# A change to a kernel

A Trainium2 kernel in raw Bass. Each change is traced through the code before it is run; then its result is given, and at the end why.

## The inputs

From the reference program:

~~~python
D_MODEL = 2048
BATCH = 1
SEQ = 512
DEPTH = 2
N_EVEN = (DEPTH + 1) // 2
N_ODD = DEPTH // 2
RMS_EPS = 1e-6
DA_HEADS = 8
DA_QK_DIM = 64
DA_V_DIM = 2 * DA_QK_DIM
DA_WIDTH = DA_HEADS * DA_V_DIM
DA_QK_WIDTH = DA_HEADS * 2 * DA_QK_DIM
DA_QBLOCK = 128
GD_HEADS = 8
GD_DK = 128
GD_DV = 128
GD_WIDTH = GD_HEADS * GD_DV
GD_QKV = 2 * GD_HEADS * GD_DK + GD_WIDTH
GD_CONV = 4
GD_CHUNK = 64
EVEN_MIX = DA_WIDTH + GD_WIDTH
EV_A_END = 2 * DA_QK_WIDTH + 2 * DA_WIDTH
EV_SPLITS = (DA_QK_WIDTH, 2 * DA_QK_WIDTH, 2 * DA_QK_WIDTH + DA_WIDTH, EV_A_END, EV_A_END + GD_QKV, EV_A_END + GD_QKV + GD_WIDTH, EV_A_END + GD_QKV + GD_WIDTH + GD_HEADS)
EVEN_IN = EV_A_END + GD_QKV + GD_WIDTH + 2 * GD_HEADS
SW_HEADS = 32
SW_KV_HEADS = 4
SW_GROUP = SW_HEADS // SW_KV_HEADS
SW_HEAD_DIM = 64
SW_WIDTH = SW_HEADS * SW_HEAD_DIM
SW_KV_WIDTH = SW_KV_HEADS * SW_HEAD_DIM
SW_WINDOW = 128
ODD_SPLITS = (SW_WIDTH, SW_WIDTH + SW_KV_WIDTH, SW_WIDTH + 2 * SW_KV_WIDTH)
def setup_inputs(seed: int = 0) -> dict:
    key = jax.random.key(seed)
    ks = jax.random.split(key, 21)
    f32 = jnp.float32
    d = D_MODEL
    def nrm(k, shape, s):
        return jax.random.normal(k, shape, f32) * s
    dt = jnp.exp(jax.random.uniform(ks[14], (N_EVEN, GD_HEADS), f32, math.log(1e-3), math.log(1e-1)))
    return {
        'x': nrm(ks[0], (BATCH, SEQ, d), 1.0),
        'c': nrm(ks[1], (BATCH, d), 1.0),
        'norm_w': 1.0 + nrm(ks[2], (DEPTH, d), 0.02),
        'ada_w': nrm(ks[3], (DEPTH, d, 3 * d), 0.5 * d ** -0.5),
        'ada_b': nrm(ks[4], (DEPTH, 3 * d), 0.02),
        'ev_w_in': nrm(ks[5], (N_EVEN, d, EVEN_IN), d ** -0.5),
        'ev_w_out': nrm(ks[6], (N_EVEN, EVEN_MIX, d), EVEN_MIX ** -0.5),
        'ev_lam_q1': nrm(ks[7], (N_EVEN, DA_QK_DIM), 0.1),
        'ev_lam_k1': nrm(ks[8], (N_EVEN, DA_QK_DIM), 0.1),
        'ev_lam_q2': nrm(ks[9], (N_EVEN, DA_QK_DIM), 0.1),
        'ev_lam_k2': nrm(ks[10], (N_EVEN, DA_QK_DIM), 0.1),
        'ev_diff_norm': 1.0 + nrm(ks[11], (N_EVEN, DA_V_DIM), 0.02),
        'ev_conv_w': nrm(ks[12], (N_EVEN, GD_CONV, GD_QKV), GD_CONV ** -0.5),
        'ev_A_log': jnp.log(jax.random.uniform(ks[13], (N_EVEN, GD_HEADS), f32, 1.0, 16.0)),
        'ev_dt_bias': dt + jnp.log(-jnp.expm1(-dt)),
        'ev_delta_norm': 1.0 + nrm(ks[15], (N_EVEN, GD_DV), 0.02),
        'od_w_in': nrm(ks[16], (N_ODD, d, ODD_IN), d ** -0.5),
        'od_w_out': nrm(ks[17], (N_ODD, SW_WIDTH, d), SW_WIDTH ** -0.5),
        'od_sinks': nrm(ks[18], (N_ODD, SW_HEADS), 0.5),
        'final_norm_w': 1.0 + nrm(ks[19], (d,), 0.02),
    }
def setup_inputs(seed=0):
    import zlib
    import numpy as np
    out = dict(_drawn_inputs(seed))
    spreads = {}
    factors = {'norm_w': 8.0,
     'ada_b': 3.316,
     'ev_lam_q1': 64.0,
     'ev_lam_k1': 64.0,
     'ev_lam_q2': 8.0,
     'ev_lam_k2': 8.0,
     'ev_diff_norm': 8.0,
     'ev_A_log': 3.03,
     'ev_delta_norm': 8.0,
     'od_sinks': 64.0,
     'final_norm_w': 8.382}
    for name, (base, spread) in spreads.items():
        noise = np.random.default_rng([zlib.crc32(name.encode()), seed]).standard_normal(out[name].shape)
        drawn = base * np.exp(spread * noise) if base else spread * noise
        out[name] = jnp.asarray(drawn.astype(out[name].dtype))
    for name, factor in factors.items():
        out[name] = (out[name] * factor).astype(out[name].dtype)
    return out
~~~

## The kernel

This version passes the check below. Parts that the changes do not touch are left out, as marked.

~~~python
from contextlib import ExitStack
import numpy as np
import concourse.bass as bass
from concourse import mybir
F32 = mybir.dt.float32
F32R = mybir.dt.float32r
ALU = mybir.AluOpType
ACT = mybir.ActivationFunctionType
AX = mybir.AxisListType.X
P = 128
D = 2048
T = 512
KC = D // P
# ... lines 14 to 18 left out
NH0 = 8
NC0 = 8
SEC0 = [5, 4, 6, 7, 0, 1, 2, 3]
N_EARLY = 6
# ... lines 23 to 28 left out
SPARE = {(0, 0): 1}
DIRECT = (2, 6, 10, 14)
ADDED = [k for k in range(KC) if k not in DIRECT]
STREAM0 = [(h, c) for h in range(NH0) for c in range(NC0) if not (c == 3 and h < N_EARLY)]
AT0 = {hc: n for n, hc in enumerate(STREAM0)}
NG1 = 4
GH = 8
SLOTS = 8
# ... lines 37 to 77 left out
def build(nc, t, debug=None):
    ctx = ExitStack()
    with ctx:
        def sb(name, shape, dt=F32, where=ctx):
            return where.enter_context(nc.sbuf_tensor(name, shape, dt))
        def sem(name):
            return ctx.enter_context(nc.semaphore(name))
        mov_hi = sb("mov_hi", [P, KC * T], F32R)
        mov_lo = sb("mov_lo", [P, KC * T], F32R)
        res = sb("res", [P, KC * T])
# ... lines 88 to 91 left out
        ones = sb("ones", [P, P])[:]
        ADA_W = 512
        ada_t = sb("ada_t", [P, 4 * ADA_W])
        ada_acc = sb("ada_acc", [P, ADA_W])
        params = sb("params", [P, PARAM_W])
        cols, conv_w, ada_b, dtb, alog, sink = [params[:, a:a + w] for a, w in PARAM_AT.values()]
        mod = sb("mod", [P, 96])
        modA = sb("modA", [P, 32])
        silu_c = sb("silu_c", [P, KC])
# ... lines 101 to 208 left out
        SA0, SA1, TR, OA, GO, GW = bank[2:8]
# ... lines 210 to 216 left out
        tanh_c = sem("tanh_c")
# ... lines 218 to 225 left out
        hn_ok = sem("hn_ok")
# ... lines 227 to 236 left out
        ada_col = sem("ada_col")
# ... lines 238 to 245 stand in the diff
        proj = sem("proj")
# ... lines 247 to 253 left out
        gates_ok = sem("gates_ok")
# ... lines 255 to 315 left out
        dy_ok = sem("dy_ok")
# ... lines 317 to 334 left out
        t1_ok = sem("t1_ok")
# ... lines 336 to 351 left out
        def wait(eng, s, v):
            if v > 0:
                eng.wait_ge(s, v)
# ... lines 355 to 360 left out
                self.eng.wait_ge(self.sem, self.n)
# ... lines 362 to 368 stand in the diff
        EW = 2 * NB_E * P
# ... lines 370 to 382 left out
        Q = [slice(32 * q, 32 * q + 32) for q in range(4)]
# ... lines 384 to 399 left out
        C_NORM, C_FIN, C_DIFF, C_DELTA = 16, 48, 64, 65
        LATE = [k for k in range(KC) if k % NH0 < NH0 - 1] + [KC - 1, NH0 - 1]
        DA_S, DA_B, DA_C, DA_T = (0, 0, 0, 13), (0, 5, 8, 13), (4, 7, 12, 15), (8, 8, 13, 18)
# ... lines 403 to 409 stand in the diff
        SCAN = ((None, 59, 61), (63, 65, 67), (68, 70, 72), (73, 75, 77))
# ... lines 411 to 414 left out
        L1_T = [[(16 * w + 17, 16 * w + 20) for w in range(4)] for g in range(NG1)]
        L1_V = [[16 * w + 25 for w in range(3)] + [73] for g in range(NG1)]
        L1_T[-1][3], L1_V[-1][3] = (66, 67), 69
        KV_SPLIT = {4: 3}
# ... lines 419 to 425 stand in the diff
            return {s: left.get(s, []) + own.get(s, []) for s in {*left, *own}}
# ... lines 427 to 432 left out
        IN_BASE = 16 * len(SPARE)
# ... lines 434 to 441 left out
        def _(sp):
            sp.dma_start(params[:], t["params"]).then_inc(in_par, 16)
            for q in range(4):
                sp.dma_start(res[:, q * 4 * T:(q + 1) * 4 * T], t["x_t"][q]).then_inc(in_x[q], 16)
            def load_w(it, m, n0):
                if it * m + n0 < 2:
                    sp.wait_ge(wle_ok, 7 + n0)
                wait(sp, w_lo_ok, it * (4 * m) + 4 * (n0 - 1))
                sp.dma_start(w_raw[w_ring(n0)][:], w_pack[bass.ds(it * m + n0, 1), :, :].rearrange("a p c -> (a p) c"))\
                    .then_inc(in_w[w_ring(n0)], 16)
            def first_ada(n, q):
                (e, h), before = PIECES[n], LAST_PIECE.get(PIECES[n][0] - 1, -1)
                if e > 0 and q in UNITS[before]:
                    sp.wait_ge(ada_p_used, P_USED[before] + UNITS[before].index(q) + 1)
# ... lines 456 to 459 left out
            def early_w(e):
                wait(sp, wle_ok, e - 1)
# ... lines 462 to 481 left out
            load_w(0, 0, 1)
# ... lines 483 to 495 stand in the diff
                        sp.wait_ge(g_spilled, 16)
# ... lines 497 to 501 left out
            def out_loads(i, n0, nxt, xr_, base):
                for c in range(2):
                    wait(sp, res_ok, i * 2 + (base + c - 1))
                    n = 2 * i + c
                    sp.dma_start(xr_[c][:, 0:T], x_spill[n] if base else t["x_t"][n // 4, :, n % 4 * T:n % 4 * T + T])\
# ... lines 507 to 523 stand in the diff
            for i in range(6):
# ... lines 525 to 538 left out
            def group_loads(g):
                for c in range(1, 9):
                    if c == 2:
                        wait(sp, s1_ok, g * GH)
                        for r in range(2):
# ... lines 544 to 550 stand in the diff
            sp.wait_ge(spilled, 16 * 16)
            load_w(0, 2, N_OUT1 + 1)
            load_w(0, 2, N_OUT1 + 2)
            sp.wait_ge(y1_ok, 4 * NG1)
# ... lines 555 to 569 left out
        def _(pe):
# ... lines 571 to 594 left out
            def ada_products(n, q):
                if q == UNITS[n][0]:
                    wait(pe, ada_col_out, n)
                pe.wait_ge(*in_piece(n, q))
                for j in range(4):
                    kk = 4 * q + j
# ... lines 601 to 609 left out
            def early(e, part):
                kk, k = part // 2, 2 * e + part // 2
# ... lines 612 to 625 left out
            for i, k in enumerate(DIRECT):
                pe.wait_ge(sq_ok, k + 1)
                mm(OA, ones, hh[i % 2][:], start=(i == 0), stop=False).then_inc(ss_d, 1)
# ... lines 629 to 632 left out
            mm(OA, ones, sqx[:], start=False, stop=True).then_inc(ss_k, 1)
# ... lines 634 to 734 left out
            def inverse_u(h, l):
                settle()
                pe.wait_ge(w_ok[l], h + 1)
                blocks(SA0, lambda q, i, c: Y[Q[q], c], lambda q, i, c: XX[Q[q], 1, c]).then_inc(u_ok[l], 1)
            def last_y(h):
                settle()
                pe.wait_ge(xlast_ok, h + 1)
                for i in range(TT):
                    for q in (0, 2):
                        c = slice(32 * i, 32 * i + 32)
                        ins = mm(SA0[Q[q + 1], c], MT[Q[q], i, 32:64], XX[Q[q], 0, c], start=True, stop=True,
                                 tile_position=(32 * q, 32 * q + 32))
                ins.then_inc(y_ok, 1)
            def last_z(h):
                settle()
                pe.wait_ge(yev_ok, h + 1)
                for i in range(TT):
                    c = slice(32 * i, 32 * i + 32)
                    for q in (0, 2):
                        mm(SA1[Q[q], P + 32 * i:P + 32 * i + 32], Y[Q[q + 1], c], XX[Q[q + 1], 1, c], start=True, stop=True,
                           tile_position=(32 * q + 32, 32 * q))
# ... lines 756 to 780 left out
            def solve(h, c):
                if c == 0:
                    settle()
                    wait(pe, gy_ok, h)
# ... lines 785 to 804 left out
            def scores(h, b):
                if b == 0:
                    pe.wait_ge(aqk_ok, h * 2 + 2)
                    pe.wait_ge(off_ok[3], h + 1)
                elif b == 2 and h < NH0 - 1:
                    pe.wait_ge(vtok_ok, h + 1)
                    if h == 0:
                        pe.wait_ge(gates_ok, 2)
                    wait(pe, dy_ok, h)
                elif b > 1 or h == NH0 - 1:
                    pe.wait_ge(da_t, h * 8 + 2 * b)
                    if h < NH0 - 1:
                        pe.wait_ge(ATev_ok, h * 4 + 2)
                E, a = P * (b + 1), DA_S_AT[b] if h < NH0 - 1 else 0
                for m, dst in enumerate(DA_BANKS[b] if h < NH0 - 1 else (SA0, SA1)):
                    mm(dst[:, a:a + E], aq[R[m], b * P:b * P + P], ak[R[m], 0:E], start=True, stop=True).then_inc(sc_ok, 1)
            def turn(h, b):
# ... lines 822 to 828 left out
                    ins = nc.tensor.transpose((SA0 if b < 2 and h < NH0 - 1 else TR)[:, j:j + P], plane(h, b)[0][0][:, j:j + P], ident)
# ... lines 830 to 855 stand in the diff
                        if slot is not None and slot // (8 * SLOTS) == first // (8 * SLOTS):
                            st.setdefault(slot - first, []).append(lambda c=c, product=product: product(h, c))
            def tail_stages(h):
                st = {}
                scan_stages(h, st, 8 * SLOTS)
                for b in range(TT):
                    last = h == NH0 - 1
# ... lines 863 to 870 stand in the diff
                st = {24: [g_rows] if h == 0 else [],
                      22: [lambda: k_tokens(h)], 26: [lambda: kk_products(h)],
# ... lines 873 to 880 stand in the diff
                        st.setdefault(slot, []).append(lambda l=l, product=product: product(h, l))
                st.setdefault(INV[3][0], []).append(lambda: last_y(h))
                st.setdefault(INV[3][1], []).append(lambda: last_z(h))
                return st
            def head(h, before=None):
# ... lines 886 to 890 left out
                    st.update({8: [gates_turn], 18: [gates_sums]})
# ... lines 892 to 898 stand in the diff
                    p = proj_part(h, s)
                    if p is not None:
                        n = AT0[h, 0] + p // SLOTS
# ... lines 902 to 914 left out
                              first=KC, order=LATE)
# ... lines 916 to 923 stand in the diff
                for c in range(2):
                    if first:
                        proj_slot(n0 + c, 2, i, SLOTS - 1, first=KC, order=LATE)
# ... lines 927 to 934 stand in the diff
            out_chunks(0, N_OUT0, 0, True, False, osq)
# ... lines 936 to 970 left out
            def scores1(g, w):
# ... lines 972 to 975 left out
                wait(pe, t1_ok, 16 * g + 4 * w)
                wait(pe, ev1_ok, g * GH + 2 * w)
                for n in range(4):
                    for half_ in range(2):
                        q0, k0 = n * P + 64 * half_, n % 2 * 256 + 64 * half_
                        for r in range(2):
                            ins = mm(SC1[n // 2][r][R[half_], k0:k0 + 192], q1[R[r], w * T + q0:w * T + q0 + 64],
                                     kcur[R[r], q0:q0 + 192], start=True, stop=True, tile_position=(64 * r, 64 * half_))
                    if n % 2 == 1:
                        ins.then_inc(s1_ok, 1)
# ... lines 986 to 993 stand in the diff
                    ins = nc.tensor.transpose((TR, OA)[u % 2][:, n * P:n * P + P], pr[u % 2][:, n * P:n * P + P], ident)
                ins.then_inc(tr1_ok, 1)
            def values1(g, w):
# ... lines 997 to 1007 left out
                for n in range(1, 4):
                    for half_, out in enumerate((GO, TR)):
                        q0 = n * P + 64 * half_
                        for r in range(2):
# ... lines 1012 to 1020 stand in the diff
                    st.setdefault(L1_T[g][w][0], []).append(lambda w=w: turn1(g, 2 * w))
# ... lines 1022 to 1028 stand in the diff
                for s in range(8 * SLOTS):
                    for f in st.get(s, []):
# ... lines 1031 to 1095 left out
        def _(act):
            f = nc.scalar.activation
            step = Chain(act, a_step)
            def split_hi(n0, m, it, q):
                r = w_ring(n0)
                if q == 0:
# ... lines 1102 to 1104 left out
                    wait(act, proj, it * m + (n0 - 1))
# ... lines 1106 to 1108 left out
            f(silu_c[:], cols[:, 0:KC], ACT.Tanh, scale=0.5).then_inc(tanh_c, 1)
            nc.scalar.preload_act_table_set("natural_log_exp_and_others")
            for k in range(KC):
                if k in DIRECT:
                    buf = hh[DIRECT.index(k) % 2]
                    wait(act, ss_d, DIRECT.index(k) - 1)
                else:
                    buf = added_buf(ADDED.index(k))
                    wait(act, sqx_ok, ADDED.index(k) - 3)
                if k % 4 == 0:
                    act.wait_ge(in_x[k // 4], 16)
                f(buf[:], res[:, k * T:k * T + T], ACT.Square).then_inc(sq_ok, 1)
# ... lines 1121 to 1123 left out
            def affine(k, A, B, buf):
                act.wait_ge(hn_ok, k + 1)
# ... lines 1126 to 1128 left out
            rstd(rstd0[:], OA, 1.0 / D).then_inc(rstd_ok, 1)
            def early_hi(e):
                act.wait_ge(in_w[e % 2], 16 * (e // 2 + 1))
                wait(act, proj_e, e - 1)
# ... lines 1133 to 1145 left out
            f(ba_f[:], PJ[0], ACT.Copy).then_inc(ba_sb, 1)
            act.wait_ge(lo_ok, KC)
# ... lines 1148 to 1153 stand in the diff
                step(f(g_tmp[1][:], g_tmp[1][:], ACT.Exp))
                f(g_tmp[1][:], g_tmp[1][:], ACT.Ln, bias=1.0).then_inc(gsteps_a, 1)
            def gates_b():
# ... lines 1157 to 1159 left out
                f(egl[:].rearrange("p t h -> p (t h)"), OA[:, 96:128], ACT.Exp).then_inc(gsteps_a, 1)
# ... lines 1161 to 1166 left out
            def conv_tanh(h, i):
# ... lines 1168 to 1170 left out
                f((tmpK, tmpQ, tmpK)[i][:], (kbuf[h % 2], cq, cv)[i][:], ACT.Tanh, scale=0.5).then_inc(tanh_ok, 1)
            def q_square(h):
                act.wait_ge(silu_ok, silu_n(h, "q"))
                wait(act, osum_ok, h)
# ... lines 1175 to 1182 left out
            def z_tanh(h, c):
# ... lines 1184 to 1186 left out
                f(tmpK[:], PJ[w_ring(n0)], ACT.Tanh, scale=0.5).then_inc(tanh_ok, 1)
            def aqk_out(h, i):
                n0 = AT0[h, 4 + i]
                act.wait_ge(proj, n0 + 1)
                f((aq, ak)[i][:], PJ[w_ring(n0)], ACT.Copy, scale=(0.125, 1.0)[i]).then_inc(aqk_ok, 1)
# ... lines 1192 to 1208 left out
            def y_copy(h):
                act.wait_ge(y_ok, h * 3 + 3)
                f(Y[Q[1], :], SA0[Q[1], 0:P], ACT.Copy)
                f(Y[Q[3], :], SA0[Q[3], 0:P], ACT.Copy).then_inc(yev_ok, 1)
# ... lines 1213 to 1215 left out
            def new_values(h, c):
                act.wait_ge(U_ok, h * 4 + c + 1)
                f(vnew[:], GW[:, 2 * P:3 * P], ACT.Copy, scale=khalf[:, c:c + 1]).then_inc(vn_ok, 1)
# ... lines 1219 to 1225 left out
            def exps(h, b):
                E = plane_cols(h, b)
                pb, s_ = plane(h, b)
                for m in range(2):
                    act.wait_ge(da_m, h * 8 + (2 * b + m + 1))
                    f(pb[m][:, E], pb[m][:, E], ACT.Exp, scale=-1.0, bias=s_[:, m:m + 1],
                      accum_out=s_[:, 2 + m:3 + m]).then_inc(da_p, 1)
# ... lines 1233 to 1242 left out
            def att_square(h):
                act.wait_ge(pv_ok, h + 1)
                f(pa[1][:], OA, ACT.Square).then_inc(dsq_ok, 1)
# ... lines 1246 to 1250 left out
            def norm_rstd(h):
                act.wait_ge(slo_ok, h * 2 + 2)
                for n, (buf, out, bias, ready) in enumerate(((tA, SA0, OEPS, grn_ok), (pa[1], SA1, LEPS, drn_ok))):
                    act.wait_ge(sums_ok, h * 2 + n + 1)
                    step(f(buf[:], out, ACT.Ln, scale=1.0 / P, bias=small[:, bias:bias + 1]))
                    f(buf[:], buf[:], ACT.Exp, scale=-0.5).then_inc(ready, 1)
            def tail_stages(h):
                st = {}
                for b in range(TT):
                    last = h == NH0 - 1
# ... lines 1261 to 1358 left out
            for k in range(KC):
                act.wait_ge(hn_ok, KC + k + 1)
                f(mov_hi[:, k * T:k * T + T], (h1 + osq)[k % 4][:], ACT.Identity, bias=mod[:, 48 + k:48 + k + 1]).then_inc(hi_ok, 1)
# ... lines 1362 to 1372 left out
            def z1_tanh(g, w):
# ... lines 1374 to 1377 left out
                f(u1[:], PJ[w_ring(n0)], ACT.Tanh, scale=0.5).then_inc(th1_ok, 1)
            def q1_copy(g, w):
                n0 = N_L1 + 2 * w
                act.wait_ge(proj, g * 8 + (n0 + 1))
                f(q1[:, w * T:w * T + T], PJ[w_ring(n0)], ACT.Copy, scale=0.125).then_inc(q1_ok, 1)
            def exps1(g, u):
                act.wait_ge(m1_ok, g * GH + u + 1)
                for n in range(4):
                    f(pr[u % 2][:, n * P:n * P + P], pr[u % 2][:, n * P:n * P + P], ACT.Exp,
                      scale=-1.0, bias=st1[u % 2][:, n:n + 1], accum_out=st1[u % 2][:, 4 + n:5 + n])
# ... lines 1388 to 1412 left out
            def split_y1(ks):
                for k in ks:
                    act.wait_ge(y1_ok, k + 1)
                    f(mov_hi[:, k * T:k * T + T], res[:, k * T:k * T + T], ACT.Copy).then_inc(hi_ok, 1)
# ... lines 1417 to 1423 left out
            def final_scale(i, c):
                n = 2 * i + c
                if n < N_POOL:
                    act.wait_ge(osq_ok, KC + n + 1)
                    f(res[:, n * T:n * T + T], res[:, n * T:n * T + T], ACT.Copy,
                      scale=cols[:, C_FIN + n:C_FIN + n + 1]).then_inc(fsc_ok, 1)
# ... lines 1430 to 1435 left out
            for p, (t0, t1) in enumerate(PARTS):
                for c in range(2):
# ... lines 1438 to 1441 left out
                    f(osq2[c][:, t0:t1], res[:, k * T + t0:k * T + t1], ACT.Square).then_inc(sq_part, 1)
                act.wait_ge(oss_ok, p + 2)
                step(f(rs2[0][:, t0:t1], (TR, OA)[p][:, t0:t1], ACT.Ln, scale=1.0 / D, bias=EPS))
                f(GO[:, t0:t1], rs2[0][:, t0:t1], ACT.Exp, scale=-0.5).then_inc(frs_ok[0], 1)
                f(rs2[1][:, t0:t1], rs2[0][:, t0:t1], ACT.Exp, scale=-0.5).then_inc(frs_ok[1], 1)
        @block.vector
        def _(dve):
# ... lines 1449 to 1459 left out
            dve.wait_ge(tanh_c, 1)
# ... lines 1461 to 1484 stand in the diff
                V.tensor_tensor((hh + sq)[k % 4][:], res[:, k * T:k * T + T], rstd0[:], ALU.mult).then_inc(hn_ok, 1)
# ... lines 1486 to 1489 left out
            def norm1(k):
                if k >= 4:
                    dve.wait_ge(lo_ok, 2 * KC + k - 3)
                V.scalar_tensor_tensor(out=(h1 + osq)[k % 4][:], in0=res[:, k * T:k * T + T], scalar=modA[:, KC + k:KC + k + 1],
                                       in1=rstd1[:], op0=ALU.mult, op1=ALU.mult).then_inc(hn_ok, 1)
            def split_lo1(k):
                dve.wait_ge(hi_ok, 2 * KC + k + 1)
                V.scalar_tensor_tensor(out=mov_lo[:, k * T:k * T + T], in0=(h1 + osq)[k % 4][:], scalar=mod[:, 48 + k:48 + k + 1],
                                       in1=mov_hi[:, k * T:k * T + T].bitcast(F32), op0=ALU.add, op1=ALU.subtract).then_inc(lo_ok, 1)
            ada_acc_of = lambda e: (ada_acc, ada_row)[e % 2][:]
            def early_ada(n, q):
                e, acc = PIECES[n][0], ada_acc_of(PIECES[n][0])[:, piece_cols(n)]
                if q == 0:
                    dve.wait_ge(silu_c_ok, 1)
                    wait(dve, ada_col, LAST_PIECE.get(e - 2, -1) + 1)
# ... lines 1505 to 1517 left out
            for m, k in enumerate(ADDED):
                if m > 0:
                    dve.wait_ge(sq_ok, k + 1)
                    wait(dve, sqx_ok, m - 1)
                    V.tensor_tensor(sqx[:], sqx[:], added_buf(m)[:], ALU.add).then_inc(sqx_ok, 1)
            def lam_sums():
# ... lines 1524 to 1526 left out
                V.tensor_reduce(small[:, 8:10], lamp[:].rearrange("p (a c) -> p a c", a=2), AX, ALU.add).then_inc(gsteps, 1)
# ... lines 1528 to 1549 left out
            for n, (e, h) in enumerate(PIECES):
# ... lines 1551 to 1557 left out
                if UNITS[n][0] == 0:
                    wait(dve, ada_col, LAST_PIECE.get(e - 2, -1) + 1)
                    V.tensor_copy(acc, GW[:, piece_cols(n)]).then_inc(ada_row_ok, 1)
                else:
                    dve.wait_ge(ade_used, D_USED[n + 1])
                    V.tensor_tensor(acc, GW[:, piece_cols(n)], acc, ALU.add).then_inc(ada_row_ok, 1)
# ... lines 1564 to 1567 left out
                V.scalar_tensor_tensor(out=modA[:, k2], in0=mod[:, KC + ks[0]:KC + ks[-1] + 1], scalar=1.0,
                                       in1=cols[:, C_NORM + ks[0]:C_NORM + ks[-1] + 1],
                                       op0=ALU.add, op1=ALU.mult).then_inc(modA_ok, 1)
# ... lines 1571 to 1725 left out
            def inverse_level(h, l):
# ... lines 1727 to 1744 left out
                else:
# ... lines 1746 to 1748 left out
                    V.tensor_scalar(tile4(X64[:])[Q[1], :, 0:32], tile4(SA1[Q[1], 0:P]), -1.0, None, ALU.mult).then_inc(xfin_ok, 1)
# ... lines 1750 to 1752 left out
            def right_side(h, c):
                dve.wait_ge(ws_ok, h * 3 + c)
                r = rhs[:, c * P:c * P + P]
                V.scalar_tensor_tensor(out=r, in0=GW[:, 0:P], scalar=c_kg[:, c, h:h + 1], in1=r,
                                       op0=ALU.mult, op1=ALU.add).then_inc(rhs_ok, 1)
            def new_state(h, c):
# ... lines 1759 to 1762 left out
                V.scalar_tensor_tensor(out=S[:], in0=S[:], scalar=egl[:, c, h:h + 1],
                                       in1=GW[:, P:2 * P], op0=ALU.mult, op1=ALU.add).then_inc(S_ok, 1)
# ... lines 1765 to 1782 left out
            def combine(h, b):
# ... lines 1784 to 1789 left out
                V.scalar_tensor_tensor(out=pb[0][:, E], in0=pb[1][:, E], scalar=s_[:, 7:8], in1=pb[0][:, E],
                                       op0=ALU.mult, op1=ALU.add).then_inc(da_a, 1)
# ... lines 1792 to 1797 left out
            def tail_stages(h):
                st = {}
                scan_stages(h, st, 8 * SLOTS)
# ... lines 1801 to 1808 stand in the diff
                st.setdefault(LAST_VALUES if last else 19, []).insert(0, lambda: sums_in(h))
                st.setdefault(LAST_VALUES + 1 if last else 21, []).append(lambda: sums_lo(h))
                st.setdefault(29, []).append(lambda: gated(h, OA, pa[1], WSUB, 0, drn_ok, dy_ok))
# ... lines 1812 to 1831 left out
            def head(h, before=None):
# ... lines 1833 to 1836 left out
                else:
                    for slot, stage in ((9, gates_a), (12, gates_b), (19, gates_c), (21, gates_d)):
                        st[slot] = [stage] + st.get(slot, [])
# ... lines 1840 to 1847 stand in the diff
                        split_y(1)
                    p = proj_part(h, s)
                    if p is not None and p % 2 == 1:
                        split_lo(AT0[h, 0] + p // SLOTS + 1, 0, 0, p % SLOTS // 2)
# ... lines 1852 to 1858 stand in the diff
                    split_y(5)
            head(0)
# ... lines 1861 to 1874 stand in the diff
                if s in LAST_W:
                    split_lo(N_OUT0 + 1, 0, 0, LAST_W.index(s))
            split_y(KC - 2)
            split_y(KC - 1)
            def add_square(n, base, osq_):
                seen = (KC - 2) * (base // KC)
                dve.wait_ge(osq_ok, base + n + 1)
# ... lines 1882 to 1884 left out
                V.tensor_tensor(acc[:], acc[:], osq_[n % 2][:], ALU.add).then_inc(acc_ok, 1)
            def out_chunks(i, n0, base, xr_, xbase, gate, osq_, last_n=False, after=None, split=False):
                for c in range(2):
                    for q in range(4):
                        if not (last_n and c == 1) and not (split and c == 0):
                            split_lo(n0 + c + 1, 2, i, q)
# ... lines 1891 to 1901 stand in the diff
                                           scalar=mod[:, bass.ds(i * 2 + (gate + c), 1)], in1=xr_[c][:, 0:T],
                                           op0=ALU.mult, op1=ALU.add).then_inc(res_ok, 1)
                    if after is not None:
                        after(i, c)
            out_chunks(0, N_OUT0, 0, xr, 0, 32, osq, split=True)
# ... lines 1907 to 1923 stand in the diff
                if k >= 1:
# ... lines 1925 to 1938 left out
            def z1_silu(g, c):
                dve.wait_ge(th1_ok, g * 4 + c + 1)
                V.scalar_tensor_tensor(out=res[:, bass.ds(g * (4 * T) + c * T, T)], in0=u1[:], scalar=1.0,
                                       in1=PJ[w_ring(N_L1 + 2 * c + 1)], op0=ALU.add, op1=ALU.mult).then_inc(z1_ok, 1)
            blk = lambda ap: ap.rearrange("p (n c) -> p n c", n=4)
            def biased1(g, w, hf):
                dve.wait_ge(s1_ok, 8 * g + 2 * w + hf + 1)
                for r in range(2):
                    if g + w + hf > 0:
                        dve.wait_ge(mn1_ok, 16 * g + 4 * w + 2 * hf - 1 + r)
                    V.scalar_tensor_tensor(out=both[r][:], in0=dist1[:, hf * 512:hf * 512 + 512],
                                           scalar=con("slope1")[:, g * GH + 2 * w + r:g * GH + 2 * w + r + 1],
                                           in1=SC1[hf][r], op0=ALU.mult, op1=ALU.subtract).then_inc(t1_ok, 1)
                if hf == 0:
                    wait(dve, tr1_ok, GH * g + 2 * w)
                for r in range(2):
                    dve.wait_ge(t1_ok, 16 * g + 4 * w + 2 * hf + r + 1)
# ... lines 1956 to 1992 left out
            def group_stages(g):
                st = {14: [lambda: v_group(g)]}
                for w in range(4):
# ... lines 1996 to 1998 left out
                    st.setdefault(16 * w + 9, []).append(lambda w=w: biased1(g, w, 0))
                    st.setdefault(16 * w + 10, []).append(lambda w=w: biased1(g, w, 1))
                    st.setdefault(16 * w + 11, []).append(lambda w=w: maxima1(g, w, 0))
# ... lines 2002 to 2008 stand in the diff
                for s in range(8 * SLOTS):
# ... lines 2010 to 2016 left out
                    if g == NG1 - 1 and s == 8 * SLOTS - 1:
# ... lines 2018 to 2025 stand in the diff
                    dve.wait_ge(hi_ok, 3 * KC + k + 1)
                    V.tensor_tensor(mov_lo[:, k * T:k * T + T], res[:, k * T:k * T + T],
# ... lines 2028 to 2033 left out
            normalize1(NG1 - 1, 7)
            split_y1(range(6, 8))
# ... lines 2036 to 2042 stand in the diff
            split_y1(range(12, 14))
            split_lo(N_OUT1 + 1, 0, 0, 3)
# ... lines 2045 to 2051 stand in the diff
            for q in range(4):
                split_lo(N_OUT1 + KC - 1, 0, 0, q)
            add_square(KC - 3, KC, osq2)
            for p, (t0, t1) in enumerate(PARTS):
                for c in range(2):
                    k = KC - 2 + c
                    dve.wait_ge(part_ok, 2 * p + c + 1)
                    dve.wait_ge(in_xr[c], 16 * 16 + IN_BASE)
                    V.scalar_tensor_tensor(out=res[:, k * T + t0:k * T + t1], in0=PJ[w_ring(N_OUT1 + k)][:, t0:t1],
                                           scalar=mod[:, 80 + k:80 + k + 1], in1=xr2[c][:, t0:t1],
                                           op0=ALU.mult, op1=ALU.add).then_inc(res_part, 1)
# ... lines 2063 to 2081 left out
    return np.ascontiguousarray(np.concatenate(parts, axis=1)), np.ascontiguousarray(np.concatenate(lam, axis=1))
def turned_tokens(x):
    return np.ascontiguousarray(np.asarray(x, np.float32)[0].T.reshape(4, 4, P, T).transpose(0, 2, 1, 3)).reshape(4, P, 4 * T)
def packed_weights(w_in0, w_out0, w_in1, w_out1):
# ... lines 2086 to 2091 left out
    for n, (w, at) in enumerate(cols):
        out[n] = w[:, at:at + P].reshape(KC, P, P).transpose(1, 0, 2)
    first = np.empty((8, P, 2, NB_E, P), np.float32)
    for b, at in enumerate([8208 - P] + [SEC0[3] * 1024 + h * P for h in range(N_EARLY)]):
        first[:, :, :, b, :] = w_in0[:, at:at + P].reshape(8, 2, P, P).transpose(0, 2, 1, 3)
# ... lines 2097 to 2103 stand in the diff
    return first.reshape(32, P, 2048), np.ascontiguousarray(late).reshape(16 * 8, P, 1024)
def turned_back(out):
    halves = [out[:, KC * a:KC * b].reshape(P, KC, b - a).transpose(2, 1, 0).reshape(b - a, D) for a, b in ((0, 256), (256, 512))]
    return np.ascontiguousarray(np.concatenate(halves, axis=0))[None]
def kernel(**inputs):
    import concourse.bacc as _bacc
    from concourse.bass_utils import run_bass_kernel_spmd as _run
    nc = _bacc.Bacc("TRN2", target_bir_lowering=False, num_devices=1)
    arrays = {"x_t": turned_tokens(inputs["x"])}
# ... lines 2113 to 2118 stand in the diff
    build(nc, t)
    r = _run(nc, [{f"in_{name}": a for name, a in arrays.items()}], core_ids=[0])
    return turned_back(r.results[0]["out_0"])
~~~

## The check

Each version is built for the chip and then run in the instruction-level simulator with its race detector on. The run must end, and the outputs must be finite and agree with the reference within bounds. A version can fail by a data race, a semaphore race, a deadlock, NaN or inf, wrong values, a read of memory that it has not written, or a refusal by the build. The simulator fills memory that was never written with NaN and refuses most reads of bytes that still belong to an earlier tile. The race detector takes semaphore waits and drains, with what follows from them, as order. Queue order serves between TensorE's matmuls and transposes, except in the row-tile case below; on another engine it does not order a compute instruction's write after an earlier compute instruction's read, whatever the distance. It also counts as data races, when nothing orders them, two engines on one PSUM bank and 32-partition quadrant, reads included; two matmuls from different row tiles of one tiling mode into one bank and quadrant; and two Pool instructions in which different Q7 cores both read or both write the same 16 partitions, the cores being counted from each operand's start partition. A wait on an engine's compute instruction covers its earlier compute instructions. Most reads of SBUF or PSUM bytes last written under another tensor's name are refused, padding included.

## Change 1, to the kernel above

~~~diff
--- before.py
+++ after.py
@@ -238,8 +238,7 @@
         ada_col_out = sem("ada_col_out")
         in_ada = [sem(f"in_ada{i}") for i in range(2)]
         ada_used = sem("ada_used")
-        ada_sum = sem("ada_sum")
-        ada_out = sem("ada_out")
+        in_row = sem("in_row")
         in_w = [sem(f"in_w{i}") for i in range(2)]
         w_hi_ok = sem("w_hi_ok")
         w_lo_ok = sem("w_lo_ok")
@@ -362,7 +361,9 @@
         QEPS = P * EPS ** 0.5
         N_POOL = 5
         ADA_AT = [32 + 4 * b for b in (0, 1, 2, 3, 8, 9, 10, 11, 4, 5, 6, 7, 12, 13, 14, 15)]
-        B_OUT0, B_L1 = NH0, NH0 + 4
+        N_LATE, LATE_FROM, LATE_SLOTS = 128, 6, 5 * 8 * SLOTS - 14
+        late_slot = [LATE_FROM + p * LATE_SLOTS // N_LATE for p in range(N_LATE)]
+        c_row, c_tanh = res[:, 4 * T:8 * T], res[:, 0:4 * T]
         OUT_D, OUT_P = [(5, 7), (7, 9), (9, 11), (11, 13), (13, 16)], [(0, 1), (1, 2), (2, 3), (3, 4), (4, 5)]
         N_OUT0 = len(STREAM0)
         N_KV, N_L1, N_OUT1 = N_OUT0 + KC, N_OUT0 + KC + 4, N_OUT0 + KC + 36
@@ -403,7 +404,6 @@
         LAST_S, LAST_C, LAST_T = (-2, 0, 3, 4), (0, 2, 4, 6), (2, 4, 7, 8)
         LAST_HI, LAST_LO = {1: 3, 4: 4, 6: 5, 8: 6}, {1: 3, 4: 4, 7: 5, 9: 6}
         LAST_W = (0, 3, 5, 7)
-        LAST_ADA = 10
         DA_S_AT = (0, P, 0, 0)
         DA_BANKS = ((SA0, SA1), (SA0, SA1), (OA[:, P:4 * P], TR), (SA0, SA1))
         SLOT_VALUES, LAST_VALUES, LAST_SUMS = 19, 9, 11
@@ -419,7 +419,6 @@
         SC1 = ((SA0, SA1), (GW, OA))
         TAIL1 = [((0, 0), (0, 1))] + [((1, n), (0, n + 2)) for n in range(5)] + [((1, 5),)]
         SPLIT1 = [range(4, 6), range(6, 8), range(8, 10), range(10, 12), range(12, 14), range(14, 15), range(15, 16)]
-        L1_ADA = (2, 4, 5, 6)
         def merged(own, before):
             left = {s - 8 * SLOTS: fs for s, fs in before.items() if s >= 8 * SLOTS}
             own = {s: fs for s, fs in own.items() if s < 8 * SLOTS}
@@ -483,13 +482,19 @@
             sp.wait_ge(ada_p_used, P_USED[-1])
             sp.wait_ge(ade_used, D_USED[-1])
             def ada_pair(n):
-                wait(sp, ada_used, 2 * n - 2)
+                wait(sp, ada_used, n - 1)
                 sp.dma_start(ada_t[:, n % 2 * 2 * ADA_W:(n % 2 + 1) * 2 * ADA_W], ada_late[n]).then_inc(in_ada[n % 2], 16)
+            sp.wait_ge(hn_ok, KC)
+            sp.dma_start(c_row, t["c_row"]).then_inc(in_row, 16)
+            for n in range(2):
+                ada_pair(n)
             def head_loads(h):
                 for c in range(NC0):
                     if (h, c) in AT0 and not (c == 0 and h == 0):
                         load_w(0, 0, AT0[h, c] + 1)
-                    ada_pair(8 * h + c)
+                    for n in range(2, N_LATE):
+                        if late_slot[n - 2] // SLOTS == h * NC0 + c - 2:
+                            ada_pair(n)
                     if c == 3 and h == 0:
                         sp.wait_ge(grow_ok, 1)
                         sp.dma_start(g_spill[:, :], kd[0:NH0, :]).then_inc(g_spilled, 16)
@@ -507,17 +512,12 @@
                         .then_inc(in_xr[c], 16)
                     if n > 0 and (nxt or n < KC - 2):
                         load_w(i, 2, n0 + c + 2)
-                    if not base and n > 0:
-                        ada_pair(8 * B_OUT0 + 2 * n)
-                        ada_pair(8 * B_OUT0 + 2 * n + 1)
             def out_stores(i):
                 for c in range(2):
                     sp.wait_ge(res_ok, i * 2 + (c + 1))
                     sp.dma_start(x_spill[bass.ds(i * 2 + c, 1), :, :].rearrange("a p t -> (a p) t"),
                                  res[:, bass.ds(i * (2 * T) + c * T, T)]).then_inc(spilled, 16)
             load_w(0, 2, N_OUT0 + 1)
-            for n in range(2):
-                ada_pair(8 * B_OUT0 + n)
             load_w(0, 2, N_OUT0 + 2)
             sp.wait_ge(dy_ok, NH0)
             out_loads(0, N_OUT0, True, xr, 0)
@@ -544,7 +544,6 @@
                             sp.dma_start(kcur[R[r], P:P + T],
                                          k_spill[bass.ds(g * 64, 64), :]).then_inc(in_kv, 16)
                     load_w(g, 8, N_L1 + c)
-                    ada_pair(8 * (B_L1 + g) + c - 1)
             group_loads(0)
             for g in range(1, NG1):
                 group_loads(g)
@@ -830,26 +829,12 @@
                 ins.then_inc(at_ok, 1)
             def values(h):
                 pe.wait_ge(ATev_ok, h * 4 + 4)
-                pe.wait_ge(ada_out, h + 1)
+                wait(pe, dy_ok, h)
                 for b in range(TT):
                     for j in range(b + 1):
                         a = (b * (b + 1) // 2 + j) * P
                         ins = mm(OA[:, b * P:b * P + P], vtok[:, j, :], AT[:, a:a + P], start=(j == 0), stop=(j == b))
                 ins.then_inc(pv_ok, 1)
-            def ada_stage(b, out):
-                pe.wait_ge(ada_used, 16 * (b + 1))
-                wait(pe, ada_out, b)
-                for j in range(4):
-                    for q in range(4):
-                        ins = mm(out[Q[q], j:j + 1], ada_acc[:, j * P + 32 * q:j * P + 32 * q + 32], ones[:, 0:1], start=True, stop=True,
-                                 tile_position=(0, 32 * q))
-                ins.then_inc(ada_sum, 1)
-            def head_ada(h):
-                if h == 0:
-                    pe.wait_ge(gates_ok, 2)
-                else:
-                    pe.wait_ge(dy_ok, h)
-                ada_stage(h, OA)
             def scan_stages(h, st, first):
                 for c, slots in enumerate(LAST_SCAN if h == NH0 - 1 else SCAN):
                     for slot, product in zip(slots, (scan_a, solve, scan_b)):
@@ -863,8 +848,6 @@
                     if not last or b > 0:
                         st.setdefault((LAST_S if last else DA_S)[b], []).append(lambda b=b: scores(h, b))
                     st.setdefault((LAST_T if last else DA_T)[b], []).append(lambda b=b: turn(h, b))
-                if not last:
-                    st[0].append(lambda: head_ada(h))
                 st.setdefault(LAST_VALUES if last else SLOT_VALUES, []).append(lambda: values(h))
                 return st
             def head_stages(h):
@@ -873,8 +856,6 @@
                       48: [lambda: v_tokens(h)],
                       I0 + 22: [lambda: across_y(h)], I0 + 24: [lambda: across_z(h)],
                       60: [lambda: av_tokens(h)]}
-                if h == NH0 - 1:
-                    st[62] = [lambda: head_ada(h)]
                 scan_stages(h, st, 0)
                 for l in (1, 2):
                     for slot, product in zip(INV[l], (inverse_y, inverse_z, inverse_u)):
@@ -892,7 +873,7 @@
                 if before is not None:
                     st[23] = [lambda: norm_sums(before)]
                 if h == NH0 - 1:
-                    st[8 * SLOTS + LAST_S[0]].append(lambda: scores(h, 0))
+                    st.setdefault(8 * SLOTS + LAST_S[0], []).append(lambda: scores(h, 0))
                 for s in range(NC0 * SLOTS):
                     for f in st.get(s, []):
                         f()
@@ -916,8 +897,6 @@
             def row_sums(stage, osq_):
                 pe.wait_ge(acc_ok, (KC - 2) * (stage + 1))
                 mm(TR, ones, (sqa0, sqa1)[stage][:], start=True, stop=False)
-                if stage == 0:
-                    ada_stage(B_OUT0 + 3, OA)
                 pe.wait_ge(osq_ok, KC * (stage + 1))
                 mm(TR, ones, osq_[1][:], start=False, stop=True).then_inc(oss_ok, 1)
             def out_chunks(i, n0, base, first, last, osq_):
@@ -927,8 +906,6 @@
                     else:
                         for s in range(SLOTS):
                             proj_slot(n0 + c, 2, i, s, (res_ok, i * 2 + (base + c - 1)))
-                            if s == 1 and c == 0 and i % 2 == 0:
-                                ada_stage(B_OUT0 + i // 2 - 1, OA)
                 if last:
                     row_sums(0, osq_)
             pe.wait_ge(dy_ok, NH0)
@@ -986,8 +963,6 @@
             def turn1(g, u):
                 pe.wait_ge(r1_ok, g * GH + u + 1)
                 wait(pe, ev1_ok, g * GH + u - 1)
-                if u == 7:
-                    pe.wait_ge(ada_out, B_L1 + g + 1)
                 if u % 2 == 0:
                     wait(pe, y1_ok, g * 4 + u // 2)
                 for n in range(4):
@@ -1012,9 +987,6 @@
                             ins = mm(out[R[r], n * 64:n * 64 + 64], vcur[R[half_], n - 1, :], prT[r][R[half_], T + q0:T + q0 + 64],
                                      start=False, stop=(n == 3), tile_position=(64 * half_, 64 * r))
                 ins.then_inc(pv1_ok, 1)
-            def ada1(g):
-                pe.wait_ge(t1_ok, 16 * g + 16)
-                ada_stage(B_L1 + g, OA)
             def group_stages(g):
                 st = {}
                 for w in range(4):
@@ -1022,7 +994,6 @@
                     st.setdefault(L1_T[g][w][1], []).append(lambda w=w: turn1(g, 2 * w + 1))
                     st.setdefault(L1_V[g][w], []).append(lambda w=w: values1(g, w))
                     st.setdefault(16 * w + 9, []).append(lambda w=w: scores1(g, w))
-                st[L1_T[g][3][0]].append(lambda: ada1(g))
                 return st
             def group(g, before=None):
                 st = merged(group_stages(g), group_stages(before) if before is not None else {66: [v_second]})
@@ -1148,6 +1119,8 @@
             for h, (buf, bank_) in enumerate(zip(hh + sq + [sqx, rstd0], (PJ[1], SA0, SA1, TR, GO, OA))):
                 act.wait_ge(proj_e, 9 + h)
                 f(buf[:], bank_, ACT.Tanh, scale=0.5).then_inc(tanh_ok, 1)
+            act.wait_ge(in_row, 16)
+            f(c_tanh, c_row, ACT.Tanh, scale=0.5).then_inc(tanh_c, 1)
             def gates_a():
                 act.wait_ge(gsteps, 2)
                 f(g_tmp[0][:], ba_t[:, :, 0:8], ACT.Tanh, scale=0.5)
@@ -1461,24 +1434,13 @@
             step(V.scalar_tensor_tensor(out=silu_c[:], in0=silu_c[:], scalar=1.0, in1=cols[:, 0:KC],
                                         op0=ALU.add, op1=ALU.mult))
             V.tensor_scalar(silu_c[:], silu_c[:], 0.5, None, ALU.mult).then_inc(silu_c_ok, 1)
-            def ada_tile(kk):
-                w, c = ada_t[:, kk % 4 * ADA_W:(kk % 4 + 1) * ADA_W], silu_c[:, kk:kk + 1]
-                if kk == 0:
-                    ins = V.tensor_scalar(ada_acc[:], w, c, None, ALU.mult)
-                else:
-                    ins = V.scalar_tensor_tensor(out=ada_acc[:], in0=w, scalar=c, in1=ada_acc[:], op0=ALU.mult, op1=ALU.add)
-                ins.then_inc(ada_used, 1)
-            def ada_next(b, kk):
-                dve.wait_ge(in_ada[kk // 2 % 2], IN_BASE + 64 * b + 16 * (kk // 4 + 1))
-                if kk > 0:
-                    dve.wait_ge(ada_used, 16 * b + kk)
-                else:
-                    wait(dve, ada_sum, b)
-                ada_tile(kk)
-            def ada_finish(b, out):
-                dve.wait_ge(ada_sum, b + 1)
-                c = slice(ADA_AT[b], ADA_AT[b] + 4)
-                V.tensor_tensor(mod[:, c], out[:, 0:4], ada_b[:, c], ALU.add).then_inc(ada_out, 1)
+            def ada_piece(p):
+                w, at = ada_t[:, p % 2 * 1024:p % 2 * 1024 + 1024], ADA_AT[p // 8] + p // 2 % 4
+                dve.wait_ge(in_ada[p % 2], IN_BASE + 16 * (p // 2 + 1))
+                wait(dve, ada_used, p)
+                V.tensor_tensor_reduce(out=w, in0=w, in1=c_row[:, p % 2 * 1024:p % 2 * 1024 + 1024], scale=0.5,
+                                       scalar=(mod if p % 2 else ada_b)[:, at:at + 1], op0=ALU.mult, op1=ALU.add,
+                                       accum_out=mod[:, at:at + 1]).then_inc(ada_used, 1)
             def norm0(k):
                 if k >= 4:
                     dve.wait_ge(lo_ok, k - 3)
@@ -1801,8 +1763,6 @@
                 last = h == NH0 - 1
                 for b in range(1 if last else 0, TT):
                     st.setdefault((LAST_S if last else DA_B)[b], []).append(lambda b=b: biased(h, b))
-                if not last:
-                    st[0].append(lambda: ada_finish(h, OA))
                 for b in range(TT):
                     st.setdefault((LAST_C if last else DA_C)[b], []).append(lambda b=b: combine(h, b))
                 st.setdefault(25, []).append(lambda: gated(h, GO, tA, WDN, NH0, grn_ok, gy_ok))
@@ -1840,8 +1800,12 @@
                 for s in range(NC0 * SLOTS):
                     for g in st.get(s, []):
                         g()
-                    if s % 4 == 0:
-                        ada_next(h, s // 4)
+                    if h == 0 and s == 4:
+                        dve.wait_ge(tanh_c, 2)
+                        step(V.scalar_tensor_tensor(out=c_row, in0=c_tanh, scalar=1.0, in1=c_row, op0=ALU.add, op1=ALU.mult))
+                    for p in range(N_LATE):
+                        if late_slot[p] == h * NC0 * SLOTS + s:
+                            ada_piece(p)
                     if h == NH0 - 1 and s == 8 * SLOTS - 2:
                         biased(h, 0)
                         split_y(0)
@@ -1852,7 +1816,6 @@
                 if h == NH0 - 1:
                     split_y(2)
                     split_y(3)
-                    ada_finish(h, OA)
                 z_silu(h, 7)
                 if h == NH0 - 1:
                     split_y(4)
@@ -1861,14 +1824,9 @@
             for h in range(1, NH0):
                 head(h, h - 1)
             tail = tail_stages(NH0 - 1)
-            def ada_four(n):
-                for kk in range(n % 4 * 4, n % 4 * 4 + 4):
-                    ada_next(B_OUT0 + n // 4, kk)
             for s in range(max(tail) + 1):
                 for g in tail.get(s, []):
                     g()
-                if s == LAST_ADA:
-                    ada_four(0)
                 if s in LAST_LO:
                     split_y(2 * LAST_LO[s])
                     split_y(2 * LAST_LO[s] + 1)
@@ -1891,11 +1849,6 @@
                     if 2 * i + c >= 2:
                         add_square(2 * i + c - 1, base, osq_)
                     n = 2 * i + c
-                    if base == 0:
-                        if n % 4 == 0 and n > 0:
-                            ada_finish(B_OUT0 + n // 4 - 1, OA)
-                        if n > 0:
-                            ada_four(n)
                     dve.wait_ge(proj, i * 2 + (n0 + c + 1))
                     dve.wait_ge(in_xr[c], i * 16 + (xbase + 16) + IN_BASE)
                     V.scalar_tensor_tensor(out=res[:, bass.ds(i * (2 * T) + c * T, T)], in0=PJ[w_ring(n0 + c)],
@@ -1907,17 +1860,16 @@
             for i in range(6):
                 out_chunks(i + 1, N_OUT0, 0, xr, 0, 32, osq)
             out_chunks(7, N_OUT0, 0, xr, 0, 32, osq)
+            dve.wait_ge(ada_used, N_LATE)
             V.scalar_tensor_tensor(out=modA[:, KC:2 * KC], in0=mod[:, 64:80], scalar=1.0,
                                    in1=cols[:, C_NORM + KC:C_NORM + 2 * KC], op0=ALU.add, op1=ALU.mult)\
                 .then_inc(modA_ok, 1)
             V.memset(kcur[:, 0:P], 0.0)
             split_lo(N_KV + 1, 0, 0, 0)
-            ada_finish(B_OUT0 + 3, OA)
             for q in (1, 2):
                 split_lo(N_KV + 1, 0, 0, q)
             dve.wait_ge(rstd_ok, 2)
             dve.wait_ge(modA_ok, len(PIECES) + 1)
-            dve.wait_ge(ada_out, B_OUT0 + 4)
             for k in range(KC + 1):
                 if k < KC:
                     norm1(k)
@@ -2002,7 +1954,6 @@
                     st.setdefault(16 * w + 12, []).append(lambda w=w: maxima1(g, w, 1))
                     st.setdefault(16 * w + 15, []).append(lambda w=w: normalize1(g, 2 * w))
                     st.setdefault(16 * w + 16, []).append(lambda w=w: normalize1(g, 2 * w + 1))
-                st[L1_T[g][3][0]].append(lambda: ada_finish(B_L1 + g, OA))
                 return st
             def group(g, before=None):
                 st = merged(group_stages(g), group_stages(before) if before is not None else {66: [v_second]})
@@ -2018,8 +1969,6 @@
                         split_y1(range(2, 4))
                     elif s % 2 == 1:
                         split_lo(N_L1 + s // SLOTS + 1, 8, g, s % SLOTS // 2)
-                    if s % 16 in L1_ADA:
-                        ada_next(B_L1 + g, s // 16 * 4 + L1_ADA.index(s % 16))
                 z1_silu(g, 3)
             def split_y1(ks):
                 for k in ks:
@@ -2036,7 +1985,6 @@
             split_lo(N_OUT1 + 1, 0, 0, 1)
             split_y1(range(8, 10))
             turn1_parts(NG1 - 1, 6)
-            ada_finish(B_L1 + NG1 - 1, OA)
             split_lo(N_OUT1 + 1, 0, 0, 2)
             split_y1(range(10, 12))
             turn1_parts(NG1 - 1, 7)
@@ -2045,7 +1993,6 @@
             split_y1(range(14, 15))
             gated1(NG1 - 1, 3)
             split_y1(range(15, 16))
-            dve.wait_ge(ada_out, 16)
             out_chunks(0, N_OUT1, KC, xr2, 8 * 16, 80, osq2, split=True)
             for i in range(6):
                 out_chunks(i + 1, N_OUT1, KC, xr2, 8 * 16, 80, osq2)
@@ -2097,7 +2044,7 @@
     return out.reshape(len(cols), P, KC * P), first.reshape(8, P, 2 * NB_E * P)
 def packed_ada(w):
     first = w[0, :, 0:2 * D].reshape(4, 4, P, 2, 8, 256).transpose(4, 0, 2, 1, 3, 5)
-    late = np.concatenate([w[0, :, 2 * D:3 * D], w[1, :, D:2 * D], w[1, :, 0:D], w[1, :, 2 * D:3 * D]], axis=1).reshape(KC // 2, 2, P, 16, 512).transpose(3, 0, 2, 1, 4)
+    late = np.concatenate([w[0, :, 2 * D:3 * D], w[1, :, D:2 * D], w[1, :, 0:D], w[1, :, 2 * D:3 * D]], axis=1).T.reshape(64, P, 2, 1024).transpose(0, 2, 1, 3)
     first = np.ascontiguousarray(first).reshape(8, 4, P, 2048)
     for e in {e for e, h in PIECES if h is not None}:
         first[e] = first[e].reshape(4, P, 4, 2, 2, P).transpose(0, 1, 4, 2, 3, 5).reshape(4, P, 2048)
@@ -2113,6 +2060,7 @@
     arrays["params"], arrays["lam"] = packed_params(inputs)
     arrays["w_pack"], arrays["w_early"] = packed_weights(*(np.asarray(inputs[n])[0] for n in ("ev_w_in", "ev_w_out", "od_w_in", "od_w_out")))
     arrays["ada_first"], arrays["ada_late"] = packed_ada(np.asarray(inputs["ada_w"]))
+    arrays["c_row"] = np.ascontiguousarray(np.broadcast_to(np.asarray(inputs["c"], np.float32).reshape(1, -1), (P, D)))
     arrays["consts0"], arrays["consts1"], arrays["consts2"] = constants()
     t = {name: nc.dram_tensor(f"in_{name}", list(a.shape), F32, kind="ExternalInput").ap() for name, a in arrays.items()}
     t["out"] = nc.dram_tensor("out_0", [P, KC * T], F32, kind="ExternalOutput").ap()
~~~

### Trace

1. The hunks in order.
 - Semaphores: `ada_sum` and `ada_out` go, `in_row` comes.
 - Constants: `B_OUT0`/`B_L1` go. `N_LATE=128`, `LATE_FROM=6`, `LATE_SLOTS=306` and `late_slot` come, with `c_row`=res[4T:8T] and `c_tanh`=res[0:4T]. `LAST_ADA` and `L1_ADA` go.
 - SP: `ada_pair(n)` waits `ada_used` n-1. `c_row` is loaded after `hn_ok` KC, then pairs 0 and 1. Later pairs follow `load_w` in `head_loads`, placed by `late_slot[n-2]//SLOTS == h*NC0+c-2`. Pairs in `out_loads` and `group_loads` go.
 - PE: `ada_stage`, `head_ada` and `ada1` go (they wrote OA). `values` waits `dy_ok` h. `turn1` loses its `ada_out` wait.
 - ACT: a Tanh writes `c_tanh` and raises `tanh_c` to 2.
 - DVE: `ada_piece` (`tensor_tensor_reduce`) replaces tile and finish. A step at head 0, s=4 forms `c_row`. `ada_used` 128 is awaited before modA.
 - Host: `packed_ada` is transposed and `c_row` is broadcast.

2. Is the layout right? The late weights become [8192, 2048], reshaped (64, P, 2, 1024) and transposed (0, 2, 1, 3), so load n holds column block n//2 and contraction half n%2. `ADA_AT[p // 8] + p // 2 % 4` names the same block, and `c_row[:, p % 2 * 1024:...]` the same half. Even pieces start from `ada_b`, odd ones from `mod`. With scale 0.5 over (tanh+1)*c this gives silu. The values agree.

3. Are the operands legal? `in0`, `in1` and `out` are fp32 SBUF operands starting at partition 0, so the two-quadrant hazard in the Trainium skill's "VectorE: DVE Perf Modes" does not arise. The scalar is [P, 1] fp32. The printed code has no other `tensor_tensor_reduce` with a pointer scalar, so the builder's acceptance is not shown.

4. Who owns res when `c_row` lands? SP waits `hn_ok` 16, after the last `norm0` read. ACT writes `c_tanh` after `in_row` 16. DVE waits `tanh_c` 2 and its `step` waits for completion before slot 6. `late_slot[127]` = 6+303 = 309, which is head 4, slot 53, before `z_silu(4, 7)`. The lines saying where `z_silu` writes are left out. Nothing printed contradicts the placement.

5. Do the halves of `ada_t` stay safe? Pair n waits for n-1 completed pieces, that is pieces 0..n-2, and piece n-2 was the last user of that half. Piece p waits `IN_BASE + 16 * (p // 2 + 1)` on `in_ada[p % 2]`, which exactly pair p completes. Safe, and so strict that piece p cannot start until pair p has been issued.

6. Can SP issue pair p in time? `head_loads` at (h, c) first runs `load_w(0, 0, AT0[h, c] + 1)`, which waits `w_lo_ok` at 4*(n0-1). SP is in order, so every pair placed at (h, c) is behind that wait. On DVE, `split_lo(AT0[h, 0] + p // SLOTS + 1, ...)` runs on odd parts: weight AT0[h,0]+1 is split in parts 1, 3, 5, 7 of head h, four counts per weight. `split_lo` itself is not printed. Its quarter index and the `4 * (n0 - 1)` waits fix the rate.

7. First trip. `late_slot` starts 6, 8, 10, 13, 15, 17. Pair 2 has late_slot[0]//8 = 0, so it sits at (0, 2), behind `load_w(0,0,3)`, which waits `w_lo_ok` 8: weights 0 and 1. Weight 1's last quarter is at slot 7, and piece 2 is at slot 10. This trip goes through. Pairs 3..6 have late_slot[1..4] in chunk 1, so they sit at c=3 of head 0, which has no `load_w`. They go out too.

8. A middle trip, head 1.
 - late_slot[24] = 6+57 = 63 and late_slot[25] = 6+59 = 65. Since 65//8 = 8, pair 27 needs h*8+c-2 = 8: h=1, c=2.
 - AT0[1,2] = 7+2 = 9, as head 0 skips one chunk. `load_w(0, 0, 10)` comes first and waits `w_lo_ok` 36, which is nine weights, 0..8.
 - Weight 8 is AT0[1,0]+1, split in head 1 by parts 1, 3, 5, 7. The body of `proj_part` is left out, but it gives one part per slot from 0, so part 7 cannot come before s=7.
 - late_slot[27] = 6 + 27*306//128 = 6+64 = 70, head 1, s=6.

9. The cycle is then explicit. DVE at head 1, s=6 runs `dve.wait_ge(in_ada[1], 16 + 16*14)`. Loads 1, 3, ..., 27 are fourteen, so the value needs pair 27. SP has not issued it, because it is held at `w_lo_ok` 36. The last quarter of weight 8 is issued by DVE at s=7 or later, behind the blocked wait. Neither queue can pass its head instruction.

10. Could the count be off by one in the kernel's favour? Weight m goes to a two-deep ring, so its load needs weight m-2 split, and 4*(m-1) counts weights 0..m-2. If weight 0 were not counted the wait would be stricter. A looser count would let the load overwrite raw weights still being read. The cycle stands.

11. Might it bite earlier? At (0, 6), `load_w(0,0,6)` waits 20: weight 4, parts 24..31. late_slot[11] = 32 puts pair 13 there, and piece 13 is at slot 37. If the missing chunk is a gap at slots 24..31, part 31 falls at slot 39 and the cycle closes already in head 0. That depends on the unprinted mapping; the failure has the same kind.

12. The remaining places.
 - `values(h)` overwrites OA: `dy_ok` h covers the reader `gated(h-1)`, and `ATev_ok` follows the block-2 read. For h=0, `scores` waits `gates_ok` 2 before.
 - `turn1(g, 7)` writes OA, and `r1_ok` is the wait the other odd units use. The lines where it is raised are left out.
 - `st.setdefault` at slot 62 mends the key that `head_ada` made.
 - `hn_ok` 16 before `c_row` depends on no later SP load in the printed lines.
 - DVE loses its `ada_used` self-waits in heads 5 to 7 and in layer 1. Whether an unseen hazard leaned on them cannot be told.

13. Weighing: arithmetic, layout and the `c_row` lifetime look right, and the unseen races are only possible. The SP/DVE cycle at pair 27 arises on every schedule, since both queues are in order and the counts are fixed. The run is expected to stop in head 1 at the latest, with DVE waiting on `in_ada` and SP on `w_lo_ok`. Forecast: a deadlock.

Verdict before the run: it deadlocks (chance of passing: 6 in 100).

### Result

The version deadlocked.

~~~text
DeadlockException: Deadlock detected!
simulate(): machine quiescent with 17 timeline(s) still parked — deadlock:
  Core 0: DVE waits for SP, SP waits for DVE.
  Core 0: DVE is stuck at I-14261 (EventSemaphore, just before kernel.py:1441): in_ada1 (Sem132) is 192 and must be >= 208. SP I-212 (DMACopy, kernel.py:486) would add 16, but comes 1 instruction after I-210, where SP is stuck; 52 more instructions would add to it.
  Core 0: SP is stuck at I-210 (DMACopy, kernel.py:449): w_lo_ok (Sem138) is 30 and must be >=
~~~

## Trying a fix

Step 9's cycle, four pairs earlier: DVE's 208 is piece 23, slot 60 of head 0; its pair sits behind `load_w(0, 0, 9)`. SP has `w_lo_ok` 30; its cut bound is 32 by the code. Pairs must precede their chunk's weight wait; swapping them keeps the `g_spill` order.

~~~diff
--- before.py
+++ after.py
@@ -491,9 +491,9 @@
             def head_loads(h):
                 for c in range(NC0):
-                    if (h, c) in AT0 and not (c == 0 and h == 0):
-                        load_w(0, 0, AT0[h, c] + 1)
                     for n in range(2, N_LATE):
                         if late_slot[n - 2] // SLOTS == h * NC0 + c - 2:
                             ada_pair(n)
+                    if (h, c) in AT0 and not (c == 0 and h == 0):
+                        load_w(0, 0, AT0[h, c] + 1)
                     if c == 3 and h == 0:
                         sp.wait_ge(grow_ok, 1)
~~~

Each pair then waits for the piece two before it, behind a weight wait that ends about one chunk earlier. The new risk is a weight load held behind those pairs; its splits likely start at least five slots later, so no cycle should arise. Races in `res` or from the removed DVE and PE waits may have been hidden by the deadlock, since lines that use them are left out. A pass is more likely than not. Chance of passing: 70 in 100.

The patched version passed the check.

The run confirms that issuing the pairs first removes the stop and that no race hidden behind it shows in the simulator (the patched version was not run on a chip). The patch cures the fault and keeps the change. It gives up a little: each `load_w` now also waits behind its position's pairs. The forecast's five-slot margin is a guess at the left-out `proj_part`. Its "Pairs must precede their chunk's weight wait" is stronger than the fault: pairs 2 to 22 went out in the old order.

## Why change 1 failed

The rule: on an in-order queue, a load must not follow a wait that is met only after the instruction that needs the load. It comes from the two queues' code.

Before the change, `ada_pair(8 * h + c)` also followed `load_w` at (h, c), but DVE first read that pair at slot 8*c of head h. The new placement puts a pair one or two chunks after its piece: pair 23 stands at (1, 1), the place of chunk 9, and piece 23 is in chunk 7.

The Trainium skill's "Debugging Trainium Hangs" names unsatisfiable semaphore waits as a cause of hangs, so a chip would likely hang too (not run).

The trace in hindsight. The forecast of a deadlock was right; step 6 and the kind of cycle in step 9 decided it. Step 13, "The SP/DVE cycle at pair 27 arises on every schedule", is false: DVE never reaches piece 27, because the cycle closes at pair 23 in head 0. Step 9 places the stop at pair 27 too, and is wrong there in the same way. Steps 7 and 8 took one part per slot from 0, which rested on the left-out `proj_part`. The 30 in the message speaks against it for head 0: with weight 0's four counts, a part in every slot would have brought 32 before slot 60. Step 11's gap at slots 24..31 would have stopped piece 13, but the run went past it. The patched version settles the doubts of steps 4 and 12 for the simulator only.

To carry over. When loads are placed behind a wait on an in-order queue, find for each load the instruction that meets that wait, in the consumer's real order, and check that it does not come after the instruction that needs the load.
